# A change to a kernel

A Trainium2 kernel in Tile. Each change is traced through the code before it is run; then its result is given, and at the end why.

## The inputs

From the reference program:

~~~python
D_MODEL = 1024
BATCH = 1
SEQ = 1024
DEPTH = 1
HEAD_DIM = 64
DA_HEADS = 8
DA_V_DIM = 2 * HEAD_DIM
NSA_HEADS = 16
NSA_GROUPS = 2
NSA_HPG = NSA_HEADS // NSA_GROUPS
CMP_BLOCK = 32
CMP_STRIDE = 16
CMP_HIDDEN = 256
SLC_BLOCK = 64
SLC_TOPN = 16
WIN = 512
Q_BLOCK = 128
SLC_Q_BLOCK = 64
D_FF = 2816
ROPE_THETA = 10000.0
EPS = 1e-6
NEG_INF = -1e30
FORCE_SCORE = 1e9
DA_QK_W = DA_HEADS * 2 * HEAD_DIM
DA_V_W = DA_HEADS * DA_V_DIM
NSA_Q_W = NSA_HEADS * HEAD_DIM
NSA_KV_W = NSA_GROUPS * HEAD_DIM
NSA_GATE_W = 3 * NSA_HEADS
IN_WIDTHS = (DA_QK_W, DA_QK_W, DA_V_W, NSA_Q_W) + (NSA_KV_W,) * 6 + (NSA_GATE_W, D_MODEL, D_MODEL)
D_IN = sum(IN_WIDTHS)
kernel_name = 'hybrid_diffattn_nsa_macaron'
_drawn_inputs = setup_inputs
def setup_inputs(seed: int = 0) -> dict:
    key = jax.random.key(seed)
    ks = jax.random.split(key, 24)
    f32 = jnp.float32
    def w(k, shape, fan_in):
        return jax.random.normal(k, shape, f32) * fan_in ** -0.5
    def gain(k, shape):
        return 1.0 + 0.05 * jax.random.normal(k, shape, f32)
    return {
        'x': jax.random.normal(ks[0], (BATCH, SEQ, D_MODEL), f32),
        'ffn1_norm': gain(ks[1], (DEPTH, D_MODEL)),
        'ffn1_w1': w(ks[2], (DEPTH, D_MODEL, D_FF), D_MODEL),
        'ffn1_w3': w(ks[3], (DEPTH, D_MODEL, D_FF), D_MODEL),
        'ffn1_w2': w(ks[4], (DEPTH, D_FF, D_MODEL), D_FF),
        'mix_norm': gain(ks[5], (DEPTH, D_MODEL)),
        'w_in': w(ks[6], (DEPTH, D_MODEL, D_IN), D_MODEL),
        'da_lambda': 0.1 * jax.random.normal(ks[7], (DEPTH, 4, HEAD_DIM), f32),
        'da_head_norm': gain(ks[8], (DEPTH, DA_HEADS, DA_V_DIM)),
        'cmp_pos': 0.1 * jax.random.normal(ks[9], (DEPTH, 2, CMP_BLOCK, HEAD_DIM), f32),
        'cmp_w1': w(ks[10], (DEPTH, 2, CMP_BLOCK * HEAD_DIM, CMP_HIDDEN), CMP_BLOCK * HEAD_DIM),
        'cmp_w2': w(ks[11], (DEPTH, 2, CMP_HIDDEN, HEAD_DIM), CMP_HIDDEN),
        'w_proj_da': w(ks[12], (DEPTH, DA_V_W, D_MODEL), DA_V_W),
        'w_proj_nsa': w(ks[13], (DEPTH, NSA_Q_W, D_MODEL), NSA_Q_W),
        'w_out': w(ks[14], (DEPTH, D_MODEL, D_MODEL), D_MODEL),
        'ffn2_norm': gain(ks[15], (DEPTH, D_MODEL)),
        'ffn2_w1': w(ks[16], (DEPTH, D_MODEL, D_FF), D_MODEL),
        'ffn2_w3': w(ks[17], (DEPTH, D_MODEL, D_FF), D_MODEL),
        'ffn2_w2': w(ks[18], (DEPTH, D_FF, D_MODEL), D_FF),
        'final_norm': gain(ks[19], (D_MODEL,)),
    }
def setup_inputs(seed=0):
    import zlib
    import numpy as np
    out = dict(_drawn_inputs(seed))
    spreads = {}
    factors = {'da_head_norm': 3.021, 'cmp_pos': 3.813, 'ffn2_norm': 3.138}
    for name, (base, spread) in spreads.items():
        noise = np.random.default_rng([zlib.crc32(name.encode()), seed]).standard_normal(out[name].shape)
        drawn = base * np.exp(spread * noise) if base else spread * noise
        out[name] = __import__('jax').numpy.asarray(drawn.astype(out[name].dtype))
    for name, factor in factors.items():
        out[name] = (out[name] * factor).astype(out[name].dtype)
    return out
~~~

## The kernel

This version passes the check below. Parts that the changes do not touch are left out, as marked.

~~~python
from contextlib import ExitStack
import concourse.bass as bass
import concourse.tile as tile
from concourse import mybir
from concourse.masks import make_identity
F32 = mybir.dt.float32
F32R = mybir.dt.float32r
AF = mybir.ActivationFunctionType
ALU = mybir.AluOpType
AX = mybir.AxisListType
PSUM = bass.MemoryType.PSUM
DRAM = bass.MemoryType.DRAM
P = 128
# ... lines 14 to 19 stand in the diff
EPS = 1e-6
NEG = -1e30
BIG = 3e38
NC = 64
GROUPS = ((0, 4), (4, 4), (8, 4), (12, 4), (16, 4), (20, 2))
# ... lines 25 to 28 left out
def open_pool(K, ctx, name, bufs, psum=False, side=None):
    kw = {"space": PSUM} if psum else {}
    if side:
        kw["side"] = side
    return ctx.enter_context(K.tc.tile_pool(name=name, bufs=bufs, reuse_waits="tile", **kw))
def mm3(nc, out, w, wk, x, start, stop):
    first = nc.tensor.matmul(out, lhsT=w[0][:, wk], rhs=x[0], start=start, stop=False)
    nc.tensor.matmul(out, lhsT=w[0][:, wk], rhs=x[1], start=False, stop=False)
    nc.tensor.matmul(out, lhsT=w[1][:, wk], rhs=x[0], start=False, stop=stop)
    return first
def gemm(nc, out, w, xs):
    return [mm3(nc, out, w, k, xs[k], k == 0, k == KD - 1) for k in range(KD)][0]
def fill_gemm(K, out, w, xs):
    for k in range(KD):
        if K.low:
            with K.tc.high_priority(offset=-K.low):
                first = mm3(K.nc, out, w, k, xs[k], k == 0, k == KD - 1)
        else:
            first = mm3(K.nc, out, w, k, xs[k], k == 0, k == KD - 1)
        if K.gate is not None:
            K.tc.add_manual_dep(first.ins, K.gate.ins.name,
# ... lines 50 to 52 left out
def drain(units):
    for u in units:
        for _ in u:
            pass
def lo_of(nc, lo, src, hi):
    nc.vector.tensor_tensor(out=lo, in0=src, in1=hi.bitcast(F32), op=ALU.subtract)
def split(nc, hi, lo, src):
# ... lines 60 to 72 stand in the diff
    nc.scalar.activation(out=z, in_=y, func=AF.Square)
    eng.tensor_tensor(out=z, in0=z, in1=m, op=ALU.mult)
    eng.tensor_scalar(out=z, in0=z, scalar1=-0.5, scalar2=1.5, op0=ALU.mult, op1=ALU.add)
    eng.tensor_tensor(out=y, in0=y, in1=z, op=ALU.mult)
def norm_split(K, tb, k, gi):
    nc = K.nc
    x = K.x[tb][k]
    g = K.gain[:, gi, k:k + 1]
    hi = K.hp.tile([P, TB], F32R, tag=f"hi{tb}_{k}", name="hi")
    lo = K.hp.tile([P, TB], F32R, tag=f"lo{tb}_{k}", name="lo")
    nc.scalar.activation(out=hi, in_=x, func=AF.Copy, scale=g)
    nc.vector.scalar_tensor_tensor(out=lo, in0=x, scalar=g, in1=hi.bitcast(F32), op0=ALU.mult, op1=ALU.subtract)
# ... lines 85 to 108 stand in the diff
        ap = open_pool(K, ctx, "ffn_a", 5)
        ps = open_pool(K, ctx, "ffn_ps", 2, True)
        pa = open_pool(K, ctx, "ffn_pa", 3, True)
        unit = 0
        for gidx, (f0, n) in enumerate(GROUPS):
            a = []
            for f in range(f0, f0 + n):
                wa, wb = first if first is not None and f == 0 else (load_w(K, w1[f]), load_w(K, w3[f]))
                af = []
                for tb in range(NTB):
                    u1 = ps.tile([P, TB], F32, tag="u1", name="u1")
                    u3 = ps.tile([P, TB], F32, tag="u3", name="u3")
# ... lines 121 to 123 left out
                    nc.vector.tensor_tensor(out=s, in0=u1, in1=K.R[tb], op=ALU.mult)
                    nc.scalar.activation(out=s, in_=s, func=AF.Silu)
                    nc.gpsimd.tensor_tensor(out=s, in0=s, in1=K.R[tb], op=ALU.mult)
                    nc.vector.tensor_tensor(out=s, in0=u3, in1=s, op=ALU.mult)
                    hi = ap.tile([P, TB], F32R, tag=f"ah{tb}", name="ah")
                    lo = ap.tile([P, TB], F32R, tag=f"al{tb}", name="al")
                    split(nc, hi, lo, s)
                    af.append((hi, lo))
# ... lines 132 to 143 stand in the diff
                    unit += 1
                    for dd in range(nd):
                        for tb in range(NTB):
# ... lines 147 to 157 stand in the diff
    for tb in range(NTB):
        m13 = K.mp.tile([P, 2, TB], F32, tag="m13", name="m13")
        m42 = K.mp.tile([P, 2, TB], F32, tag="m42", name="m42")
        if cmp is not None:
            uf = K.mq.tile([P, 2, TB], F32, tag="uf", name="uf")
        sl = slice(tb * TB, (tb + 1) * TB)
        for a in range(2):
            ps = K.gm.tile([P, TB], F32, tag="gm", name="gm")
            yield from fill_gemm(K, ps, w[a], K.h[tb])
            nc.vector.tensor_tensor(out=m13[:, a], in0=ps, in1=K.cR[:, sl], op=ALU.mult)
            nc.vector.tensor_tensor(out=m42[:, a], in0=ps, in1=K.sR[:, sl], op=ALU.mult)
            if cmp is not None:
                nc.vector.tensor_tensor(out=uf[:, a], in0=ps, in1=K.R[tb], op=ALU.mult)
        nc.gpsimd.tensor_tensor(out=m13[:, 0], in0=m13[:, 0], in1=m42[:, 1], op=ALU.subtract)
        nc.gpsimd.tensor_tensor(out=m13[:, 1], in0=m13[:, 1], in1=m42[:, 0], op=ALU.add)
        rh = K.mp.tile([P, 2, TB], F32R, tag="rh", name="rh")
        rl = K.mp.tile([P, 2, TB], F32R, tag="rl", name="rl")
        split(nc, rh, rl, m13)
        for hl, t in ((0, rh), (1, rl), (2, rh))[:scr.shape[0]]:
# ... lines 177 to 182 left out
def v_da_unit(K, h):
    nc = K.nc
    w = load_w(K, K.A["win"][C_VDA + h])
    for tb in range(NTB):
        ps = K.gm.tile([P, TB], F32, tag="gm", name="gm")
        yield from fill_gemm(K, ps, w, K.h[tb])
        vt = K.mp.tile([P, TB], F32, tag="m13", name="vt")
# ... lines 190 to 193 left out
        vh = K.mp.tile([P, 4, P], F32R, tag="rh", name="vh")
        vl = K.mp.tile([P, 4, P], F32R, tag="rl", name="vl")
        split(nc, vh, vl, tr)
        for hl, t in ((0, vh), (1, vl)):
            nc.sync.dma_start(out=K.s_v[h][hl][:, tb * 4:tb * 4 + 4], in_=t.bitcast(F32))
def v_ns_unit(K, br):
    nc = K.nc
    w = load_w(K, K.A["win"][C_V2 + br])
    for tb in range(NTB):
        ps = K.gm.tile([P, TB], F32, tag="gm", name="gm")
# ... lines 204 to 214 left out
def raw_unit(K, kv):
    nc = K.nc
    w = load_w(K, K.A["win"][C_RAW + kv])
    for tb in range(NTB):
        ps = K.gm.tile([P, TB], F32, tag="gm", name="gm")
# ... lines 220 to 223 left out
def g_unit(K):
    nc = K.nc
    w = load_w(K, K.A["win"][C_G])
    for tb in range(NTB):
        ps = K.gm.tile([P, TB], F32, tag="gm", name="gm")
# ... lines 229 to 241 left out
def gate_unit(K, c):
    nc = K.nc
    w = load_w(K, K.A["win"][C_GATE + c])
    for tb in range(NTB):
        ps = K.gm.tile([P, TB], F32, tag="gm", name="gm")
# ... lines 247 to 252 left out
    K.y = []
    for tb in range(NTB):
# ... lines 255 to 261 left out
def pda_unit(K, d):
    nc = K.nc
    w = load_w(K, K.A["wda"][d])
    for tb in range(NTB):
        ps = K.gm.tile([P, TB], F32, tag="gm", name="gm")
        yield from fill_gemm(K, ps, w, K.y[tb])
        vt = K.mp.tile([P, TB], F32, tag="m42", name="vt")
        nc.scalar.activation(out=vt, in_=ps, func=AF.Copy)
        nc.sync.dma_start(out=K.s_mix[tb][d][:, 2], in_=vt)
def compress_load(K, kv):
    nc = K.nc
    bt = K.cz.tile([P, 2, T], F32, tag="bt", name="bt")
    nc.gpsimd.memset(bt[:, :, T - 1:T], 0.0)
    for l2 in range(2):
        nc.sync.dma_start(out=bt[l2 * 64:(l2 + 1) * 64, :, 0:T - l2],
                          in_=K.s_raw[kv].rearrange("(g d) t -> d g t", g=2)[:, :, l2:T])
    K.bt[kv] = bt
# ... lines 279 to 287 stand in the diff
    for g in range(2):
        nc.vector.tensor_tensor(
            out=f[:, :, g].rearrange("p j n -> p n j"),
# ... lines 291 to 313 stand in the diff
            for hc in range(2):
                nc.tensor.matmul(ps[:, 0:128], lhsT=K.cw2k[:, hc, a], rhs=G[:, hc], start=hc == 0, stop=hc == 1)
            for g in range(2):
                for s in range(4):
                    r = slice(s * 32, (s + 1) * 32)
                    src = ps[r, g * 64:(g + 1) * 64]
                    nc.scalar.activation(out=K.kbh[r, g, a, s], in_=src, func=AF.Copy)
                    lo_of(nc, K.kbl[r, g, a, s], src, K.kbh[r, g, a, s])
    else:
        for g in range(2):
            ps = K.sc.tile([P, TB], F32, tag="sc", name="vcp")
            gd = K.cz.tile([P, 2, 2, NC], F32, tag="gd", name="gd")
            for r in range(2):
                nc.vector.tensor_copy(out=gd[:, :, r], in_=G[:, :, g])
            for hc in range(2):
                nc.tensor.matmul(ps[:, 0:64], lhsT=gd[:, hc], rhs=K.cw2v[:, hc], start=hc == 0, stop=hc == 1)
            for r in range(2):
                rs = slice(r * 64, (r + 1) * 64)
                nc.scalar.activation(out=K.vc[rs, g, r, 0], in_=ps[rs, 0:64], func=AF.Copy)
                lo_of(nc, K.vc[rs, g, r, 1], ps[rs, 0:64], K.vc[rs, g, r, 0])
def cmp_block(K, u, tb, uh, ul):
    nc = K.nc
    g = u // 2
    ptr = [K.tr.tile([P, TB], F32, tag="tr", name="ptr") for _ in range(2)]
    for ii in range(2):
        sc = K.sc.tile([P, 2, 256], F32, tag="sc", name="sc")
        i0 = tb * 4 + ii * 2
        for z in range(2):
            cs = slice((ii * 2 + z) * P, (ii * 2 + z + 1) * P)
# ... lines 343 to 383 left out
def da_scores(K, h, m, step):
# ... lines 385 to 394 left out
    for z in range(2):
# ... lines 396 to 398 left out
        nm = K.sm.tile([P, 2], F32, tag="nm", name="nm")
        pt = []
        for c in range(2):
            pc = K.pp.tile([P, T], F32, tag="Pt", name="Pt")
# ... lines 403 to 414 left out
def tr_split(K, blocks):
# ... lines 416 to 418 left out
    for b, src in enumerate(blocks):
        nc.tensor.transpose(tr[:, b * P:(b + 1) * P], src, K.ident)
    hi = K.tp.tile([P, TB], F32R, tag="th", name="th")
    lo = K.tp.tile([P, TB], F32R, tag="tl", name="tl")
    split(nc, hi[:, 0:n], lo[:, 0:n], tr[:, 0:n])
    return hi, lo
def da_pv(K, h, m, ps, o):
# ... lines 426 to 428 left out
    for jj in range(m + 1):
# ... lines 430 to 433 left out
        hi, lo = tr_split(K, [p[:, j * P:(j + 1) * P] for p, j in blk])
        for j, c0, n in ((j0, 0, 2 * P), (j1, 2 * P, (len(blk) - 2) * P)):
            dst = o[:, cb + 2 * P - n:cb + 2 * P]
            first = m % 2 == 0 and j == 0
            last = m % 2 == 1 and j == 2 * m + 1
# ... lines 439 to 442 left out
def da_finish(K, h, H, o):
    nc = K.nc
    ob = K.op.tile([P, TB], F32, tag="ob", name="ob")
    nc.scalar.activation(out=ob, in_=o, func=AF.Copy)
    sq = K.op.tile([P, TB], F32, tag="sq", name="sq")
    nc.scalar.activation(out=sq, in_=ob, func=AF.Square)
    tot = K.tr.tile([P, TB], F32, tag="tr", name="tot")
    nc.tensor.matmul(tot, lhsT=K.ones, rhs=sq, start=True, stop=True)
    m = K.op.tile([P, TB], F32, tag="sq", name="m")
# ... lines 452 to 456 left out
    yo = [K.op.tile([P, TB], F32R, tag=t, name="yo") for t in ("sq", "zr")]
    split(nc, yo[0], yo[1], ob)
    for i in range(2):
        nc.sync.dma_start(out=K.s_yda[H][h][:, i], in_=yo[i].bitcast(F32))
def da_load(K, h):
    nc = K.nc
    p, s0 = h // 2, (h % 2) * 2
    K.k = []
    for c in range(2):
        t = K.kp.tile([P, T], F32R, tag="k", name="kt")
        nc.sync.dma_start(out=t.bitcast(F32), in_=K.s_k[p][:, :, s0 + c].rearrange("h a d t -> (h a) d t"))
        K.k.append(t)
    K.v = []
    for hl in range(2):
        t = K.vp.tile([P, 8, P], F32R, tag="v", name="vt")
        nc.sync.dma_start(out=t.bitcast(F32), in_=K.s_v[h][hl])
        K.v.append(t)
    K.vv[h] = K.v
def ns_load_group(K, g):
    nc = K.nc
    K.kb = []
    for br in range(2):
        kk = []
        for hl in range(2):
            t = K.kp.tile([P, T], F32R, tag=f"k{br}{hl}", name="kt")
            for dup in range(2):
                nc.sync.dma_start(out=t[dup * 64:(dup + 1) * 64].bitcast(F32), in_=K.s_kv[hl, :, br * 2 + g])
            kk.append(t)
        v = K.kp.tile([P, 8, P], F32R, tag=f"v{br}", name="vt")
        nc.sync.dma_start(out=v.bitcast(F32), in_=K.s_v2[br][g])
        K.kb.append((kk[0], kk[1], v))
def ns_scores(K, hd, m, qt, step):
    nc = K.nc
    res = []
    for i in (2 * m, 2 * m + 1):
# ... lines 492 to 495 left out
        nm = K.sm.tile([P, 2], F32, tag="nm", name="nm")
        qs = qt[:, (i % 4) * P:(i % 4 + 1) * P]
        p0 = K.pp.tile([P, T], F32, tag="P0", name="Ps")
        p1 = K.pp.tile([P, 5 * P], F32, tag="P1", name="Pw")
        scores(K, [(qs, k, 0) for k in K.kb[0][:2]], w, K.slab[:, T - w:T], nm[:, 0:1], p0, l[:, 0:1])
        mk = K.slab[:, T - ww:T] if i < 4 else K.wslab
# ... lines 502 to 510 left out
def ns_pv(K, hd, m, res, o, pc, g, par, kb):
# ... lines 512 to 514 left out
        for hl in range(2):
# ... lines 516 to 518 left out
    for jj in range(m + 1):
# ... lines 520 to 525 left out
        for jj in range(m + 1):
# ... lines 527 to 531 left out
    else:
# ... lines 533 to 535 left out
        work.append([(1, 0, lo_j), (1, 1, 2 * m + 1)])
    for wi, blk in enumerate(work):
        srcs = []
        for br, z, j in blk:
            p0, p1, b0 = res[z]
            srcs.append(p0[:, j * P:(j + 1) * P] if br == 0 else p1[:, (j - b0) * P:(j - b0 + 1) * P])
        hi, lo = tr_split(K, srcs)
        b = 0
        while b < len(blk):
            br, z, j = blk[b]
            n = 2 if b + 1 < len(blk) and blk[b + 1][2] == j else 1
            dst = o[:, cb + z * P:cb + (z + n) * P]
            v = kb[br][2][:, j]
            last = m % 2 == 1 and wi == len(work) - 1 and b + n == len(blk)
            nc.tensor.matmul(dst, lhsT=v, rhs=hi[:, b * P:(b + n) * P], start=False, stop=False, skip_group_check=True)
            nc.tensor.matmul(dst, lhsT=v, rhs=lo[:, b * P:(b + n) * P], start=False, stop=last, skip_group_check=True)
            b += n
def ns_fold(K, par, o, y):
    nc = K.nc
    ob = K.op.tile([P, TB], F32, tag="of", name="of")
    with K.tc.high_priority(offset=HP_FOLD):
        nc.scalar.activation(out=ob, in_=o, func=AF.Copy)
    mine = slice(par * 64, par * 64 + 64)
    other = slice(64 - par * 64, 128 - par * 64)
    nc.gpsimd.tensor_scalar(out=y[mine], in0=ob[other], scalar1=1.0, scalar2=1.0, op0=ALU.mult, op1=ALU.mult)
    nc.gpsimd.tensor_tensor(out=y[mine], in0=y[mine], in1=ob[mine], op=ALU.add)
def ns_out(K, pr, H, y):
    nc = K.nc
    yo = K.op.tile([P, 2, TB], F32R, tag="yo", name="yo")
    split(nc, yo[:, 0], yo[:, 1], y)
    nc.sync.dma_start(out=K.s_yns[H][pr], in_=yo.bitcast(F32))
class Filler:
    def __init__(self, K, units, ksteps, steps):
        self.K, self.units, self.rate, self.due = K, units, ksteps / steps, 0.0
        self.gen = self.run()
    def run(self):
        for u in self.units:
            yield from u()
    def step(self):
        self.K.gate = self.K.last if GATE else None
        self.due += self.rate
        while self.due >= 1.0:
            self.due -= 1.0
            next(self.gen, None)
        self.K.gate = None
    def end(self):
        for _ in self.gen:
            pass
def mix(K):
    nc, A = K.nc, K.A
    with ExitStack() as ctx:
        cst = open_pool(K, ctx, "mconst", 1)
        K.slab = cst.tile([P, T], F32, name="slab")
        nc.sync.dma_start(out=K.slab, in_=A["slab"])
        K.G = cst.tile([P, 8, 48], F32, name="G")
        K.vc = cst.tile([P, 2, 2, 2, 64], F32R, name="vc")
        nc.vector.memset(K.vc.bitcast(F32), 0.0)
        K.lam = cst.tile([P, 2], F32, name="lam")
        K.hgain = cst.tile([P, 8], F32, name="hgain")
        nc.sync.dma_start(out=K.hgain, in_=A["hgain"])
        nc.vector.tensor_scalar(out=K.hgain, in0=K.hgain, scalar1=1.0 - LAM_INIT, scalar2=None, op0=ALU.mult)
        with ExitStack() as c1:
            rp = open_pool(K, c1, "rope", 1)
            K.cR = rp.tile([P, T], F32, name="cR")
            K.sR = rp.tile([P, T], F32, name="sR")
            nc.sync.dma_start(out=K.cR, in_=A["cos"])
            nc.sync.dma_start(out=K.sR, in_=A["sin"])
            for tb in range(NTB):
                sl = slice(tb * TB, (tb + 1) * TB)
                for t in (K.cR, K.sR):
                    nc.vector.tensor_tensor(out=t[:, sl], in0=t[:, sl], in1=K.R[tb], op=ALU.mult)
            K.mp = open_pool(K, c1, "mp", 1)
            prelim(K)
            da_phase(K)
        ns_phase(K)
def prelim(K):
    nc, A = K.nc, K.A
    with ExitStack() as ctx:
        c0 = open_pool(K, ctx, "pc", 1)
        K.mq = open_pool(K, ctx, "mq", 1)
        K.cp = open_pool(K, ctx, "cp", 2)
        K.tr = open_pool(K, ctx, "tr0", 2, True)
        K.sc = open_pool(K, ctx, "sc0", 2, True)
        K.gm = open_pool(K, ctx, "gm0", 4, True)
        K.cmask = c0.tile([P, 8, NC], F32, name="cmask")
        K.rowv = c0.tile([P, 8], F32, name="rowv")
        K.pos = c0.tile([P, 2, 16], F32, name="pos")
        K.cw2k = c0.tile([P, 2, 2, P], F32, name="cw2k")
        K.cw2v = c0.tile([P, 2, 64], F32, name="cw2v")
        for t, n in ((K.cmask, "cmask"), (K.rowv, "rowv"), (K.pos, "pos"), (K.cw2k, "cw2k"), (K.cw2v, "cw2v")):
            nc.sync.dma_start(out=t, in_=A[n])
        lp = c0.tile([P, 4, 64], F32, name="lp")
        nc.sync.dma_start(out=lp, in_=A["lam"].partition_broadcast(P))
        pr = c0.tile([P, 2, 64], F32, name="pr")
        nc.vector.tensor_tensor(out=pr, in0=lp[:, 0::2], in1=lp[:, 1::2], op=ALU.mult)
# ... lines 631 to 636 left out
        K.kbh = c0.tile([P, 2, 2, 4, NC], F32R, name="kbh")
        K.kbl = c0.tile([P, 2, 2, 4, NC], F32R, name="kbl")
        K.Gc = c0.tile([P, 8, 16], F32, name="Gc")
        nc.vector.memset(K.kbh.bitcast(F32), 0.0)
        nc.vector.memset(K.kbl.bitcast(F32), 0.0)
        for kv in range(2):
            drain([raw_unit(K, kv)])
# ... lines 644 to 676 left out
B_NP = 6
B_DT = 2
B_NT = 3
B_NO = 1
B_NPC = 2
LOW_DA = 20
LOW_NS = 100
GATE = True
HP_FOLD = 0
TR_DA = 2
PACE_DA = 16
PACE_NS = 128
# ... lines 689 to 695 stand in the diff
                                  open_pool(K, ctx, "do", 1))
        K.sp = open_pool(K, ctx, "sp1", 2, True)
        K.tr = open_pool(K, ctx, "tr1", TR_DA, True)
        K.ops = open_pool(K, ctx, "o1", 1, True)
        K.gm = open_pool(K, ctx, "gm1", 3 - TR_DA, True)
        pend = None
        def finish(h, m, res):
            if m % 2 == 0:
                K.o = K.ops.tile([P, TB], F32, tag="o", name="o")
            da_pv(K, h, m, res, K.o)
            if m % 2 == 1:
                da_finish(K, h, m // 2, K.o)
        for p in range(4):
            ng = NG_DA // 2
            fill = (Filler(K, da_units(K, p + 2), 96, PACE_DA) if p < 2 else
                    Filler(K, gate_units(K, range((p - 2) * ng, (p - 1) * ng)), 16 * ng, PACE_DA))
            for h in (2 * p, 2 * p + 1):
                da_load(K, h)
                for m in range(4):
                    res = da_scores(K, h, m, fill.step)
                    if AHEAD_DA:
                        if pend:
                            finish(*pend)
                        pend = (h, m, res)
                    else:
                        finish(h, m, res)
            fill.end()
        if pend:
            finish(*pend)
AHEAD_DA = True
AHEAD_NS = True
def ns_phase(K):
    nc = K.nc
    K.low = LOW_NS
    with ExitStack() as ctx:
        K.wslab = open_pool(K, ctx, "wsl", 1).tile([P, 5 * P], F32, name="wslab")
        nc.sync.dma_start(out=K.wslab, in_=K.A["wslab"])
        K.mp = open_pool(K, ctx, "mp2", 2)
        K.kp, K.qp, K.pcp = open_pool(K, ctx, "nk", 1), open_pool(K, ctx, "nq", 3), open_pool(K, ctx, "npc", B_NPC)
        K.pp, K.sm, K.tp, K.op = (open_pool(K, ctx, "np", B_NP), open_pool(K, ctx, "nsm", 6), open_pool(K, ctx, "nt", B_NT),
                                  open_pool(K, ctx, "no", B_NO))
        K.sp = open_pool(K, ctx, "sp2", 2, True)
        K.tr = open_pool(K, ctx, "tr2", 2, True)
        K.ops = open_pool(K, ctx, "o2", 1, True)
        K.gm = open_pool(K, ctx, "gm2", 1, True)
        units = gate_units(K, range(NG_DA, 16))
        units.append(lambda: pda_load(K))
        units += [lambda d=d: pda_unit(K, d) for d in range(KD)]
        fill = Filler(K, units, 16 * (16 - NG_DA + KD), PACE_NS)
        pend = None
        def finish(hd, m, res, st, g, par):
            if m % 2 == 0:
                K.o = K.ops.tile([P, TB], F32, tag="o", name="o")
            ns_pv(K, hd, m, res, K.o, st[0], g, par, st[2])
            if m % 2 == 1:
                ns_fold(K, par, K.o, st[1])
                if par:
                    ns_out(K, hd // 2, m // 2, st[1])
        for g in range(2):
            ns_load_group(K, g)
            for pr in range(4 * g, 4 * g + 4):
                for H in range(2):
                    pc = K.pcp.tile([P, 2, TB], F32R, tag="pc", name="pc")
                    nc.sync.dma_start(out=pc.bitcast(F32), in_=K.s_pc[pr][H])
                    y = K.op.tile([P, TB], F32, tag="y", name="y")
                    for par in range(2):
                        hd = pr * 2 + par
                        qt = K.qp.tile([P, TB], F32R, tag="q", name="qt")
                        nc.sync.dma_start(out=qt.bitcast(F32), in_=K.s_qns[hd // 4][:, :, hd % 4, :, H * TB:(H + 1) * TB]
                                          .rearrange("h a d t -> (h a) d t"))
                        for m in (2 * H, 2 * H + 1):
                            res = ns_scores(K, hd, m, qt, fill.step)
                            args = (hd, m, res, (pc, y, K.kb), g, par)
                            if AHEAD_NS:
                                if pend:
                                    finish(*pend)
                                pend = args
                            else:
                                finish(*args)
        fill.end()
        if pend:
            finish(*pend)
def proj(K, open_x, after):
    nc, A = K.nc, K.A
    with ExitStack() as ctx:
        mdp = open_pool(K, ctx, "md", 1, side="right")
        md = [[], []]
        with ExitStack() as c2:
            sp = open_pool(K, c2, "sg", 3, side="right")
            ps = open_pool(K, c2, "pj", 4, True)
            ys = []
            for tb in range(NTB):
                ys.append([])
                for k in range(KD):
                    t = [K.hp.tile([P, TB], F32R, tag=f"{n}{tb}_{k}", name="yl") for n in ("hi", "lo")]
                    for i in range(2):
                        nc.sync.dma_start(out=t[i].bitcast(F32), in_=K.s_yns[tb][k][:, i])
                    ys[tb].append(t)
            for d in range(KD):
                w = load_w(K, A["wns"][d])
                for tb in range(NTB):
# ... lines 797 to 799 left out
                    nc.gpsimd.tensor_tensor(out=sg[:, 0], in0=sg[:, 0], in1=sg[:, 2], op=ALU.mult)
                    o = ps.tile([P, TB], F32, tag="pj", name="pj")
                    gemm(nc, o, w, ys[tb])
                    nc.vector.tensor_tensor(out=sg[:, 1], in0=o, in1=sg[:, 1], op=ALU.mult)
                    nc.gpsimd.tensor_tensor(out=sg[:, 0], in0=sg[:, 0], in1=sg[:, 1], op=ALU.add)
                    hi = mdp.tile([P, TB], F32R, tag=f"hi{tb}_{d}", name="mh")
                    lo = mdp.tile([P, TB], F32R, tag=f"lo{tb}_{d}", name="ml")
                    split(nc, hi, lo, sg[:, 0])
                    md[tb].append((hi, lo))
        open_x()
        ps = open_pool(K, ctx, "po", 3, True)
        for d in range(KD):
            w = load_w(K, A["wout"][d])
            for tb in range(NTB):
                nc.sync.dma_start(out=K.x[tb][d], in_=K.s_x[tb][d])
                o = ps.tile([P, TB], F32, tag="po", name="po")
                gemm(nc, o, w, md[tb])
                nc.vector.tensor_tensor(out=K.x[tb][d], in0=o, in1=K.x[tb][d], op=ALU.add)
                after(tb, d)
LAM_INIT = 0.8 - 0.6
def body(tc, A, out):
    nc = tc.nc
    K = Ctx()
    K.tc, K.nc, K.A = tc, nc, A
    K.low, K.vv, K.gate = 0, {}, None
    K.h, K.acc, K.R = [None] * 2, [None] * 2, [None] * 2
    with ExitStack() as ctx:
        const = open_pool(K, ctx, "const", 1)
        K.wst = open_pool(K, ctx, "wst", B_ST)
        K.whl = open_pool(K, ctx, "whl", B_W)
        K.hp = open_pool(K, ctx, "h", 1)
        K.rp = open_pool(K, ctx, "rstd", 1)
        dr = ctx.enter_context(tc.tile_pool(name="scr", bufs=1, space=DRAM))
        K.s_q = [dr.tile([3, 2, 4, 32, T], F32, name=f"sq{p}") for p in range(4)]
        K.s_k = [dr.tile([2, 2, 4, 32, T], F32, name=f"sk{p}") for p in range(4)]
        K.s_qns = [dr.tile([2, 2, 4, 32, T], F32, name=f"sqn{p}") for p in range(4)]
        K.s_kv = dr.tile([2, 2, 4, 32, T], F32, name="skv")
        K.s_v = [[dr.tile([P, 8, P], F32, name=f"sv{h}_{i}") for i in range(2)] for h in range(8)]
        K.s_v2 = [[dr.tile([P, 8, P], F32, name=f"sv2{h}_{i}") for i in range(2)] for h in range(2)]
        K.s_raw = [dr.tile([P, T], F32, name=f"sraw{h}") for h in range(2)]
        K.s_pc = [[dr.tile([P, 2, TB], F32, name=f"spc{h}_{i}") for i in range(2)] for h in range(8)]
        K.s_mix = [[dr.tile([P, 3, TB], F32, name=f"smx{i}_{h}") for h in range(8)] for i in range(2)]
        K.s_yda = [[dr.tile([P, 2, TB], F32, name=f"syd{i}_{h}") for h in range(8)] for i in range(2)]
        K.s_yns = [[dr.tile([P, 2, TB], F32, name=f"syn{i}_{h}") for h in range(8)] for i in range(2)]
        K.s_x = [[dr.tile([P, TB], F32, name=f"sx{i}_{h}") for h in range(8)] for i in range(2)]
        K.ones = const.tile([P, P], F32, name="ones")
        nc.vector.memset(K.ones, 1.0)
        K.ident = const.tile([P, P], F32, name="ident")
        make_identity(nc, K.ident)
        K.gain = const.tile([P, 4, KD], F32, name="gain")
# ... lines 850 to 867 stand in the diff
                norm_stat(K, tb, d)
            ffn(K, A["f1w1"], A["f1w3"], A["f1w2"], after1, first)
        mix(K)
        with ExitStack() as c2:
            K.pt = open_pool(K, c2, "tot2", 1, True)
            def open_x():
                xp = open_pool(K, c2, "x2", 1)
                K.np = open_pool(K, c2, "norm2", 2)
                K.x = [[xp.tile([P, TB], F32, name=f"xx{tb}_{k}") for k in range(KD)] for tb in range(NTB)]
            def after2(tb, d):
# ... lines 878 to 891 stand in the diff
    return np.ascontiguousarray(w.reshape(k // P, P, n // P, P).transpose(2, 1, 0, 3))
def tile_w2(w):
    import numpy as np
    w = w.reshape(NF, P, KD, P)
    units = []
    for f0, n in GROUPS:
        nd = KD // n
        for u in range(n):
            units.append(w[f0:f0 + n, :, u * nd:(u + 1) * nd, :].transpose(1, 2, 0, 3).reshape(P, KD, P))
    return np.ascontiguousarray(np.stack(units))
def win_columns():
    import numpy as np
    r = np.arange
    cols = []
    def pair(bases):
        for a in range(2):
            cols.append(np.concatenate([b + a * 32 + r(32) for b in bases]))
# ... lines 909 to 921 left out
    return np.concatenate(cols)
def pack(I):
    import numpy as np
    I = {k: np.asarray(v) for k, v in I.items()}
    ca = np.ascontiguousarray
    o = {}
    o["x"] = ca(I["x"][0].T.reshape(KD, P, NTB, TB).transpose(2, 1, 0, 3))
    g = [I["ffn1_norm"][0], I["mix_norm"][0], I["ffn2_norm"][0], I["final_norm"]]
    o["gains"] = ca(np.stack([v.reshape(KD, P).T for v in g], 1))
    for n in (1, 2):
        o[f"f{n}w1"] = tile_w(I[f"ffn{n}_w1"][0])
        o[f"f{n}w3"] = tile_w(I[f"ffn{n}_w3"][0])
        o[f"f{n}w2"] = tile_w2(I[f"ffn{n}_w2"][0])
    o["win"] = tile_w(I["w_in"][0][:, win_columns()])
    o["wda"] = tile_w(I["w_proj_da"][0])
    o["wns"] = tile_w(I["w_proj_nsa"][0])
    o["wout"] = tile_w(I["w_out"][0])
# ... lines 939 to 945 stand in the diff
    o["cw2v"] = ca(w2[1].transpose(1, 0, 2))
    p = np.arange(P)[:, None]
    c = np.arange(P)[None, :]
    tri = np.where(c <= p, 0.0, NEG).astype(np.float32)
    z = np.zeros((P, P), np.float32)
    o["slab"] = ca(np.concatenate([z] * 7 + [tri], 1))
    o["wslab"] = ca(np.concatenate([np.where(c > p, 0.0, NEG).astype(np.float32)] + [z] * 3 + [tri], 1))
    t = np.arange(T).reshape(8, P).T
    n = np.arange(NC)
    valid = (16 * n[None, None, :] + 31 <= t[:, :, None]) & (n[None, None, :] < 63)
    o["cmask"] = ca(np.where(valid, 0.0, NEG).astype(np.float32))
    o["rowv"] = ca((t >= 31).astype(np.float32))
    inv = (1.0 / (np.float32(10000.0) ** (np.arange(0, 64, 2, dtype=np.float32) / np.float32(64)))).astype(np.float32)
    ang = np.arange(T, dtype=np.float32)[None, :] * np.tile(inv, 4)[:, None]
    o["cos"] = ca(np.cos(ang).astype(np.float32))
    o["sin"] = ca(np.sin(ang).astype(np.float32))
    return o
def kernel(**inputs):
# ... lines 964 to 969 left out
    A = {k: nc.dram_tensor(f"in_{k}_dram", v.shape, mybir.dt.from_np(v.dtype), kind="ExternalInput").ap()
# ... lines 971 to 977 left out
~~~

## The check

Each version is built for the chip and then run in the instruction-level simulator with its race detector on. The run must end, and the outputs must be finite and agree with the reference within bounds. A version can fail by a data race, a semaphore race, a deadlock, NaN or inf, wrong values, a read of memory that it has not written, or a refusal by the build. The simulator fills memory that was never written with NaN and refuses most reads of bytes that still belong to an earlier tile. Tile gives a tile its slot at its first write; tiles of one tag take their slots in the order in which the code first writes them, while other ready work may be reordered; a deadlock over slots is found when the kernel is built.

## Change 1, to the kernel above

~~~diff
--- before.py
+++ after.py
@@ -14,6 +14,7 @@
 T = 1024
 TB = 512
 NTB = 2
+HB = 256
 D = 1024
 KD = 8
 NF = 22
@@ -60,13 +61,22 @@
     nc.scalar.activation(out=hi, in_=src, func=AF.Copy)
     lo_of(nc, lo, src, hi)
 def load_w(K, src):
+    return load_w_parts(K, src, 1)()
+def load_w_parts(K, src, n):
     nc = K.nc
     st = K.wst.tile([P, KD, P], F32, tag="wst", name="wst")
-    nc.sync.dma_start(out=st, in_=src)
     hi = K.whl.tile([P, KD, P], F32R, tag="whi", name="whi")
     lo = K.whl.tile([P, KD, P], F32R, tag="wlo", name="wlo")
-    split(nc, hi, lo, st)
-    return hi, lo
+    at = [0]
+    def part():
+        r = slice(at[0] * KD // n, (at[0] + 1) * KD // n)
+        nc.sync.dma_start(out=st[:, r], in_=src[:, r])
+        split(nc, hi[:, r], lo[:, r], st[:, r])
+        at[0] += 1
+        return hi, lo
+    return part
+def log_exp(K):
+    K.tc.keep_in_program_order(K.nc.scalar.preload_act_table_set("natural_log_exp_and_others"))
 def newton_rsqrt(nc, y, z, m, eng):
     nc.scalar.activation(out=y, in_=m, func=AF.Ln)
     nc.scalar.activation(out=y, in_=y, func=AF.Exp, scale=-0.5)
@@ -85,24 +95,40 @@
     if k == 0:
         K.h[tb] = []
     K.h[tb].append((hi, lo))
-def norm_stat(K, tb, k):
+def norm_stat(K, tb, k, eng=None):
     nc = K.nc
     x = K.x[tb][k]
     if k == 0:
         K.acc[tb] = K.np.tile([P, TB], F32, tag="nacc", name="nacc")
         nc.scalar.activation(out=K.acc[tb], in_=x, func=AF.Square)
     else:
-        sq = K.np.tile([P, TB], F32, tag="nsq", name="nsq")
+        sq = K.np.tile([P, TB], F32, tag=f"nsq{tb * K.sq2}", name="nsq")
         nc.scalar.activation(out=sq, in_=x, func=AF.Square)
-        nc.gpsimd.tensor_tensor(out=K.acc[tb], in0=K.acc[tb], in1=sq, op=ALU.add)
+        (eng or nc.gpsimd).tensor_tensor(out=K.acc[tb], in0=K.acc[tb], in1=sq, op=ALU.add)
     if k == KD - 1:
         tot = K.pt.tile([P, TB], F32, tag="tot", name="tot")
         nc.tensor.matmul(tot, lhsT=K.ones, rhs=K.acc[tb], start=True, stop=True)
-        m = K.np.tile([P, TB], F32, tag="nsq", name="nm")
+        m = K.np.tile([P, TB], F32, tag=f"nsq{tb * K.sq2}", name="nm")
         nc.vector.tensor_scalar(out=m, in0=tot, scalar1=1.0 / D, scalar2=EPS, op0=ALU.mult, op1=ALU.add)
         K.R[tb] = K.rp.tile([P, TB], F32, tag=f"R{tb}", name="R")
         newton_rsqrt(nc, K.R[tb], K.acc[tb], m, nc.vector)
-def ffn(K, w1, w3, w2, after, first=None):
+def tail_stat(K, c, k):
+    nc = K.nc
+    x = K.x[1][k][:, c]
+    sq = K.np.tile([P, HB], F32, tag="tsq0" if k == 0 else f"tsq{k % 3 + 1}", name="tsq")
+    nc.scalar.activation(out=sq, in_=x, func=AF.Square)
+    if k == 0:
+        K.tacc = sq
+    elif k < KD - 1:
+        nc.vector.tensor_tensor(out=K.tacc, in0=K.tacc, in1=sq, op=ALU.add)
+    else:
+        tot = K.pt.tile([P, TB], F32, tag="tot", name="tot")[:, 0:HB]
+        nc.tensor.matmul(tot, lhsT=K.ones, rhs=K.tacc, start=True, stop=False)
+        nc.tensor.matmul(tot, lhsT=K.ones, rhs=sq, start=False, stop=True)
+        m = K.np.tile([P, HB], F32, tag="tsq1", name="nm")
+        nc.vector.tensor_scalar(out=m, in0=tot, scalar1=1.0 / D, scalar2=EPS, op0=ALU.mult, op1=ALU.add)
+        newton_rsqrt(nc, K.R[1][:, c], K.tacc, m, nc.vector)
+def ffn(K, w1, w3, w2, after, first=None, tail=None):
     nc = K.nc
     with ExitStack() as ctx:
         sb = open_pool(K, ctx, "ffn_sb", 3)
@@ -132,12 +158,12 @@
                 a.append(af)
             last = gidx == len(GROUPS) - 1
             nd = KD // n
-            def acc(w, dd, d, tb):
-                o = pa.tile([P, TB], F32, tag="acc", name="acc")
+            def acc(w, dd, d, tb, c=slice(0, TB)):
+                o = pa.tile([P, TB], F32, tag="acc", name="acc")[:, c]
                 for i in range(n):
-                    mm3(nc, o, w, dd * n + i, a[i][tb], i == 0, i == n - 1)
-                nc.vector.scalar_tensor_tensor(out=K.x[tb][d], in0=o, scalar=0.5, in1=K.x[tb][d],
-                                               op0=ALU.mult, op1=ALU.add)
+                    mm3(nc, o, w, dd * n + i, [t[:, c] for t in a[i][tb]], i == 0, i == n - 1)
+                x = K.x[tb][d][:, c]
+                nc.vector.scalar_tensor_tensor(out=x, in0=o, scalar=0.5, in1=x, op0=ALU.mult, op1=ALU.add)
             if not last:
                 for u in range(n):
                     w = load_w(K, w2[unit])
@@ -147,11 +173,21 @@
                             acc(w, dd, u * nd + dd, tb)
             else:
                 ws = [load_w(K, w2[unit + u]) for u in range(n)]
-                for tb in range(NTB):
+                log_exp(K)
+                blocks = [(tb, slice(0, TB)) for tb in range(NTB)]
+                if tail is not None:
+                    blocks[1:] = [(1, slice(0, HB)), (1, slice(HB, TB))]
+                for tb, c in blocks:
                     for u in range(n):
                         for dd in range(nd):
-                            acc(ws[u], dd, u * nd + dd, tb)
-                            after(tb, u * nd + dd)
+                            d = u * nd + dd
+                            acc(ws[u], dd, d, tb, c)
+                            if tail is None or tb == 0:
+                                after(tb, d)
+                            else:
+                                tail_stat(K, c, d)
+                            if d == KD - 1 and tail is not None:
+                                tail(tb, c)
 def rope_pair(K, c, scr, cmp=None):
     nc = K.nc
     w = [load_w(K, K.A["win"][c]), load_w(K, K.A["win"][c + 1])]
@@ -279,9 +315,8 @@
 def compress_half(K, kv, q):
     nc, A, bt = K.nc, K.A, K.bt[kv]
     if q == 0:
-        K.hid = [K.sc.tile([P, TB], F32, tag="sc", name="hid") for _ in range(2)]
-    hid = K.hid
-    ws = [load_w(K, A["cw1"][kv, hc, q]) for hc in range(2)]
+        K.hid = K.sc.tile([P, TB], F32, tag="sc", name="hid")
+    ws = [load_w(K, A["cw1"][kv, 2 * q + i]) for i in range(2)]
     bh = K.cz.tile([P, 8, 2, 63], F32R, tag="bh", name="bh")
     bl = K.cz.tile([P, 8, 2, 63], F32R, tag="bl", name="bl")
     f = K.cz.tile([P, 8, 2, 63], F32, tag="bf", name="bf")
@@ -291,23 +326,31 @@
             in0=bt[:, g, q * 16:q * 16 + 1008].rearrange("p (n t) -> p n t", t=16)[:, :, 0:16:2],
             in1=K.pos[:, kv, q * 8:q * 8 + 8].unsqueeze(1).broadcast_to([P, 63, 8]), op=ALU.add)
     split(nc, bh, bl, f)
+    hid = K.hid[0:126, 0:256]
     for jj in range(8):
-        for hc in range(2):
-            mm3(nc, hid[hc][:, 0:126], ws[hc], jj, (bh[:, jj], bl[:, jj]), q == 0 and jj == 0, q == 1 and jj == 7)
+        wh, wl = (t[:, jj % 4 * 2:jj % 4 * 2 + 2].rearrange("p a c -> p (a c)") for t in ws[jj // 4])
+        h, l = (t[:, jj].rearrange("p g n -> p (g n)") for t in (bh, bl))
+        nc.tensor.matmul(hid, lhsT=h, rhs=wh, start=q == 0 and jj == 0, stop=False)
+        nc.tensor.matmul(hid, lhsT=l, rhs=wh, start=False, stop=False)
+        nc.tensor.matmul(hid, lhsT=h, rhs=wl, start=False, stop=q == 1 and jj == 7)
 def compress_fin(K, kv):
-    nc, hid = K.nc, K.hid
+    nc = K.nc
     G = K.cz.tile([P, 2, 2, NC], F32, tag=f"G{kv}", name="Gel")
     nc.vector.memset(G, 0.0)
+    r = slice(0, 126)
+    u = K.cz.tile([P, 256], F32, tag="gu", name="gu")
+    nc.scalar.activation(out=u[r], in_=K.hid[r, 0:256], func=AF.Copy)
+    t = K.cz.tile([P, 256], F32, tag="gt", name="gt")
+    nc.vector.tensor_tensor(out=t[r], in0=u[r], in1=u[r], op=ALU.mult)
+    nc.vector.tensor_scalar(out=t[r], in0=t[r], scalar1=0.044715, scalar2=1.0, op0=ALU.mult, op1=ALU.add)
+    nc.vector.tensor_tensor(out=t[r], in0=t[r], in1=u[r], op=ALU.mult)
+    nc.scalar.activation(out=t[r], in_=t[r], func=AF.Tanh, scale=0.7978845608028654)
+    nc.vector.tensor_scalar(out=t[r], in0=t[r], scalar1=0.5, scalar2=0.5, op0=ALU.mult, op1=ALU.add)
+    nc.vector.tensor_tensor(out=t[r], in0=t[r], in1=u[r], op=ALU.mult)
+    gt = K.sc.tile([P, 2, 256], F32, tag="sc", name="gT")
     for hc in range(2):
-        u = K.cz.tile([P, 2, 63], F32, tag="gu", name="gu")
-        nc.scalar.activation(out=u, in_=hid[hc][:, 0:126], func=AF.Copy)
-        t = K.cz.tile([P, 2, 63], F32, tag="gt", name="gt")
-        nc.vector.tensor_tensor(out=t, in0=u, in1=u, op=ALU.mult)
-        nc.vector.tensor_scalar(out=t, in0=t, scalar1=0.044715, scalar2=1.0, op0=ALU.mult, op1=ALU.add)
-        nc.vector.tensor_tensor(out=t, in0=t, in1=u, op=ALU.mult)
-        nc.scalar.activation(out=t, in_=t, func=AF.Tanh, scale=0.7978845608028654)
-        nc.vector.tensor_scalar(out=t, in0=t, scalar1=0.5, scalar2=0.5, op0=ALU.mult, op1=ALU.add)
-        nc.vector.tensor_tensor(out=G[:, hc, :, 0:63], in0=t, in1=u, op=ALU.mult)
+        nc.tensor.transpose(gt[:, hc, 0:126], t[r, hc * P:(hc + 1) * P], K.ident[r, r])
+    nc.vector.tensor_copy(out=G[:, :, :, 0:63], in_=gt[:, :, 0:126].rearrange("p h (g n) -> p h g n", g=2))
     if kv == 0:
         for a in range(2):
             ps = K.sc.tile([P, TB], F32, tag="sc", name="kcp")
@@ -689,7 +732,7 @@
 def da_phase(K):
     nc = K.nc
     K.low = LOW_DA
-    K.tc.keep_in_program_order(nc.scalar.preload_act_table_set("natural_log_exp_and_others"))
+    log_exp(K)
     with ExitStack() as ctx:
         K.kp, K.vp, K.qp = open_pool(K, ctx, "dk", B_DK), open_pool(K, ctx, "dv", B_DV), open_pool(K, ctx, "dq", B_DQ)
         K.pp, K.sm, K.tp, K.op = (open_pool(K, ctx, "dp", B_DP), open_pool(K, ctx, "dsm", 6), open_pool(K, ctx, "dt", B_DT),
@@ -850,18 +893,20 @@
         nc.sync.dma_start(out=K.gain, in_=A["gains"])
         with ExitStack() as c1:
             xp = open_pool(K, c1, "x", 1)
-            K.np = open_pool(K, c1, "norm1", 2)
+            K.np, K.sq2 = open_pool(K, c1, "norm1", 2), 1
             K.pt = open_pool(K, c1, "tot1", 1, True)
             K.x = [[xp.tile([P, TB], F32, name=f"x{tb}_{k}") for k in range(KD)] for tb in range(NTB)]
-            first = []
-            for tb, w in ((0, "f1w1"), (1, "f1w3")):
-                first.append(load_w(K, A[w][0]))
+            log_exp(K)
+            parts = [load_w_parts(K, A[w][0], 2) for w in ("f1w1", "f1w3")]
+            first = [None, None]
+            for tb in range(NTB):
                 for k in range(KD):
+                    if tb == 0 and k % 2 == 0:
+                        first[k // 4] = parts[k // 4]()
                     nc.sync.dma_start(out=K.x[tb][k], in_=A["x"][tb, :, k])
                     norm_split(K, tb, k, 0)
-            for tb in range(NTB):
-                for k in range(KD):
-                    norm_stat(K, tb, k)
+                    norm_stat(K, tb, k, nc.vector if tb or k % 2 else nc.gpsimd)
+            K.sq2 = 0
             def after1(tb, d):
                 nc.sync.dma_start(out=K.s_x[tb][d], in_=K.x[tb][d])
                 norm_split(K, tb, d, 1)
@@ -878,14 +923,14 @@
                 norm_split(K, tb, d, 2)
                 norm_stat(K, tb, d)
             proj(K, open_x, after2)
-            ffn(K, A["f2w1"], A["f2w3"], A["f2w2"], lambda tb, d: norm_stat(K, tb, d))
-            fp = open_pool(K, c2, "fin", 4)
-            for tb in range(NTB):
+            def tail(tb, c):
                 for k in range(KD):
-                    f = fp.tile([P, TB], F32, tag="f", name="f")
-                    nc.vector.scalar_tensor_tensor(out=f, in0=K.x[tb][k], scalar=K.gain[:, 3, k:k + 1],
-                                                   in1=K.R[tb], op0=ALU.mult, op1=ALU.mult)
-                    nc.sync.dma_start(out=out[tb, :, k], in_=f)
+                    x = K.x[tb][k][:, c]
+                    eng = nc.vector if c.start and k % 2 else nc.gpsimd
+                    eng.scalar_tensor_tensor(out=x, in0=x, scalar=K.gain[:, 3, k:k + 1], in1=K.R[tb][:, c],
+                                             op0=ALU.mult, op1=ALU.mult)
+                    nc.sync.dma_start(out=out[tb, :, k, c], in_=x)
+            ffn(K, A["f2w1"], A["f2w3"], A["f2w2"], lambda tb, d: norm_stat(K, tb, d, nc.vector), None, tail)
 def tile_w(w):
     import numpy as np
     k, n = w.shape
@@ -939,7 +984,7 @@
     o["lam"] = ca(I["da_lambda"][0])
     o["hgain"] = ca(I["da_head_norm"][0].T)
     w1 = I["cmp_w1"][0].reshape(2, 2, 8, P, 2, P)
-    o["cw1"] = ca(w1.transpose(0, 4, 1, 3, 2, 5))
+    o["cw1"] = ca(w1.reshape(2, 4, 4, P, 256).transpose(0, 1, 3, 2, 4).reshape(2, 4, P, 8, P))
     o["pos"] = ca(I["cmp_pos"][0].reshape(2, 16, P).transpose(2, 0, 1))
     w2 = I["cmp_w2"][0].reshape(2, 2, P, 64)
     o["cw2k"] = ca(np.stack([np.tile(w2[0][:, :, a * 32:(a + 1) * 32], (1, 1, 4)) for a in range(2)], 2).transpose(1, 0, 2, 3))
~~~

### Trace

1. Hunks in order.
 - `HB = 256` is a new constant.
 - `load_w` becomes one call of `load_w_parts` (tags `wst`, `whi`, `wlo`); `log_exp` wraps the table preload.
 - `norm_stat` gains `eng` and tag `nsq{tb * K.sq2}`. `tail_stat` is new: tags `tsq0..3`, `tot`, in-place write of `K.R[1][:, c]`.
 - `ffn` gains `tail`; `acc` takes a column slice; the last group splits tb 1 into two 256-column halves.
 - `compress_half` and `compress_fin`: one hidden PSUM tile with swapped operands, then two transposes.
 - `da_phase` calls `log_exp`.
 - `body`: interleaved first loads and statistics; `tail` writes x in place and stores it; pool `fin` is gone.
 - `cw1` is repacked.

2. Weight parts. With n=1, `r` is 0:8, the old load. With n=2 the parts are 0:4 and 4:8. In `body`, k=0 and k=2 call `parts[0]`, k=4 and k=6 call `parts[1]`, and `first[k // 4]` receives (hi, lo) at indices 0,0,1,1. Could a matmul read an unfilled half? Both halves are written at tb 0, before `ffn` is traced, so Tile's read-after-write tracking covers all eight columns. First writes of one tag run parts[0] then parts[1], and parts[0] is complete before parts[1] needs a slot. Closed.

3. First statistics. `K.sq2` is set to 1 before the first `norm_stat` and to 0 before `after1`. Tb 0 uses `nsq0`, tb 1 uses `nsq1`, two buffers each. Trip k=0 writes `acc`; at tb 0 k=1 adds on VectorE, k=2 on GpSimd; k=7 adds, sums by the ones matmul, and writes `m` in the same tag. Each square is released after its add, so the eighth tile finds a slot. The alternation of engines on `K.acc[tb]` is a tracked dependency. `tot` has one buffer; tb 1 waits for tb 0's `m`, which waits for nothing later. No cycle.

4. `acc` with a slice. For c = 256:512, `o` is columns 256:512 of a fresh `acc` tile, 1 KiB inside one bank. `[t[:, c] for t in a[i][tb]]` gives hi and lo, [128, 256]. The first matmul has start at i == 0; the page on PSUM in the Trainium skill says this clears the bits of the whole bank, and no other group lives in that tile. The update touches only `x[:, c]`. Correct.

5. `tail_stat`, c = 0:256. At k=0 `tacc` is the square in `tsq0`. Trips k=1..6 use tags 2,3,1,2,3,1 and add into `tacc`. At k=7 the square is in `tsq2` and is not added; the two matmuls sum tacc (k 0..6) and sq (k 7) into `tot`, start then stop. So each k counts once. `m` takes `tsq1`; the second half takes the other buffer of `tsq0`. Does writing `tacc` as the Newton scratch precede the matmul's read? It is a later write to the same tile, so Tile orders it.

6. In-place `K.R[1][:, c]`. The old R[1] is read by the u1 line of `ffn` and by the GpSimd multiply after the Silu. All of those, the last group included, are traced before the block loop, so the overwrite waits for them. Who reads the new half? Only `tail(1, c)`, the same columns. For tb 0 `norm_stat` makes a new R tile in tag `R0`; its slot waits for the old readers, all earlier. No stale read remains.

7. `tail`. It runs at d == 7, where u=1, dd=3 for n=2, nd=4, after the statistic. For tb 0 `c.start` is 0, so GpSimd does all eight; for c.start 256 odd k goes to VectorE. All operands are SBUF, fp32. The Trainium skill does not say whether GpSimd takes the three-operand form; it bars PSUM operands. The in-place x of half 0 is disjoint from half 1's later `acc` and squares, and the tb 0 squares were traced first. The store `out[tb, :, k, c]` has [128, 512] or [128, 256], matching x. Every output column is stored once.

8. `log_exp` in the last group sits after the Silus and the weight splits. Later ScalarE work there is Square, Ln, Exp. The weights' slots depend only on earlier matmuls, so fixed order brings no cycle in the printed lines.

9. Repacked `cw1`. 2048 rows become 4 × 4 × 128; load (2q+i) and inner c hold chunk 8q+4i+c. For jj=5: `ws[1]`, columns 2:4, chunk 8q+5, the wanted one. First jj=0 gives chunk 8q, last jj=7 gives 8q+7. The pair of 128 columns flattens to 256 hidden columns in order hc*128+c.

10. Hidden matmul. lhsT is [128, 126] from `bh`, (2, 63) contiguous; rhs [128, 256]; out [126, 256]. Both operands are F32R from `split`. 24 matmuls per half, start only at q=0 jj=0, stop at q=1 jj=7. One bank, one group. Fewer `sc` tiles are held than before.

11. `compress_fin`. `u[r]` and `t[r]` cover partitions 0:126; rows 126 and 127 are never read, since the transposes take `t[r, ...]` with `ident[r, r]`, K=126, output [128, 126]. Two transposes fill columns 0:126 and 256:382 of `gt`, and the copy reads exactly those. (g n) splits into 2 × 63, into G[:, hc, g, 0:63]; column 63 stays the memset zero. The hidden tile is free after `u`, so `gt` and the later `kcp` fit two slots. Values match the old layout.

12. Space. `norm2` grows by four tags × two buffers × 1 KiB = 8 KiB. It is open beside `md` in `proj`: 64 (h) + 64 (md) + 32 (x) + 16 + 4 + about 1.1 = 181.1 KiB, plus the weight pools. `B_ST` and `B_W` are not printed, so the total cannot be formed. Two of each would add 24 KiB, about 205 of 208. PSUM in `ffn` stays at 4 + 3 + 1 = 8 banks.

13. Weighing. Nothing traced gives a wrong value, a race or a stale read. The riskiest new access is the in-place overwrite of `K.R[1][:, c]`, closed by the group's lines that read `K.R[tb]` all being traced before the block loop. The remaining doubts are the space in `proj` and the GpSimd operand form, both refusals if they occur. A pass is the forecast.

Verdict before the run: it passes the check (chance of passing: 77 in 100).

### Result

The version was refused by the build.

~~~text
ValueError: I-25651: Engine Pool is invalid for TensorScalarPtr instruction. Must be DVE. A scalar_tensor_tensor runs only on the Vector engine (DVE), and the compiler refuses the program. Use nc.vector.scalar_tensor_tensor
  line 1019, in kernel: body(tc, A, out)
  line 933, in body: ffn(K, A["f2w1"], A["f2w3"], A["f2w2"], lambda tb, d: norm_stat(K, tb, d, nc.vector), None, tail)
  line 190, in ffn: tail(tb, c)
  line 930, in tail: eng.scalar_tensor_tensor(out=x, in0=x, scalar=K.gain[:, 3, k:k + 1], in1=K.R[tb][:, c],
~~~

## Trying a fix

The message refuses Pool for a `TensorScalarPtr` instruction; line 930 is the `eng.scalar_tensor_tensor` call in `tail`, reached from `tail(tb, c)` at line 190. The change's line `eng = nc.vector if c.start and k % 2 else nc.gpsimd` picks GpSimd at tb 0, k = 0, since `c.start` is 0. It would do so for all eight k of tb 0, all eight of the first half of tb 1 and four of the second: 20 of 24 calls. Step 7 left this form open. Those 20 need the gain and `K.R` products without it. ScalarE already scales by `g` in `norm_split`, and GpSimd already multiplies by `K.R[tb]` in `ffn`; this pair keeps the engine split. The form occurs on GpSimd at no other printed place: `norm_stat` passes its `eng` only to `tensor_tensor`.

~~~diff
--- before.py
+++ after.py
@@ -927,7 +927,11 @@
                 for k in range(KD):
                     x = K.x[tb][k][:, c]
-                    eng = nc.vector if c.start and k % 2 else nc.gpsimd
-                    eng.scalar_tensor_tensor(out=x, in0=x, scalar=K.gain[:, 3, k:k + 1], in1=K.R[tb][:, c],
-                                             op0=ALU.mult, op1=ALU.mult)
+                    g = K.gain[:, 3, k:k + 1]
+                    if c.start and k % 2:
+                        nc.vector.scalar_tensor_tensor(out=x, in0=x, scalar=g, in1=K.R[tb][:, c],
+                                                       op0=ALU.mult, op1=ALU.mult)
+                    else:
+                        nc.scalar.activation(out=x, in_=x, func=AF.Copy, scale=g)
+                        nc.gpsimd.tensor_tensor(out=x, in0=x, in1=K.R[tb][:, c], op=ALU.mult)
                     nc.sync.dma_start(out=out[tb, :, k, c], in_=x)
             ffn(K, A["f2w1"], A["f2w3"], A["f2w2"], lambda tb, d: norm_stat(K, tb, d, nc.vector), None, tail)
~~~

Each of the 20 calls becomes two operations that the passing kernel already uses on these engines. The square reads x before the scaling overwrites it, and the store follows the second product, all tracked by Tile. No tile is added; rounding changes by at most an extra step. What remains is a fault hidden behind the refusal: the 8 KiB that `norm2` gains beside `md`, or the table preload order. Neither looks likely, so a pass is expected. Chance of passing: 85 in 100.

The patched version passed the check.

The run confirms that the refusal came from the Pool calls and that no second fault hid behind it: space and table order held too. It was not run on a chip. The patch cures the fault. For 20 of the 24 updates it gives up the single fused instruction and adds a ScalarE pass with a tracked wait before GpSimd. Issuing all 24 on `nc.vector` in `tail`, as the message advises, would also lift the refusal; that version was not run.

## Why change 1 failed

The deciding rule is that a `scalar_tensor_tensor` runs only on the Vector engine; it comes from the build's message. Before the change, the final loop named `nc.vector` outright for this product, so the rule could not be broken there. A two-tensor multiply is allowed on GpSimd, as the line of `ffn` that multiplies `s` by `K.R[tb]` already showed.

On a chip. The build refuses this version, so no program exists and nothing reaches a chip.

The trace in hindsight. Step 7 reached the very call, left open whether GpSimd takes the form, and went on to shapes and stores. That treats a rule not found as permission. Step 13 listed the operand form as a remaining doubt, yet forecast a pass.

The printed code gave a strong hint, though no proof. Every other printed `scalar_tensor_tensor`, in `norm_split`, in `acc` and in the removed final loop, is issued as `nc.vector`. The printed GpSimd compute calls are `memset`, `tensor_tensor` and `tensor_scalar`. The diff was therefore the first printed use of this instruction on Pool, and it occurs on every build, with no dependence on schedule.

Step 7 also left out that block (1, 0:256) sends all eight k to GpSimd. The patched version has no such Pool call. It adds no tile, so its pass also settles the space doubt of step 12. Step 8 listed the later ScalarE work as Square, Ln and Exp, and so missed the `AF.Copy` of `norm_split`, which `after1` runs in the last group of the first `ffn`; this has no bearing on the refusal.

To carry over. When a change moves an instruction to another engine through a variable such as `eng`, check that this exact instruction is allowed there. A `scalar_tensor_tensor` on `nc.gpsimd` is refused by the build, even where `tensor_tensor` on the same operands is accepted.
